# A change to a kernel

A Trainium2 kernel in raw Bass. Each change is traced through the code before it is run; then its result is given, and at the end why.

## The inputs

From the reference program:

~~~python
D_MODEL = 2048
BATCH = 1
SEQ = 256
DEPTH = 1
ATTN_WIDTH = D_MODEL // 2
ATTN_HEAD_DIM = 128
ATTN_HEADS = ATTN_WIDTH // ATTN_HEAD_DIM
DILATED_BRANCHES = ((128, 1), (512, 4), (2048, 16))
ROPE_THETA = 500000.0
ROPE_DIM = ATTN_HEAD_DIM // 4
HG_WIDTH = D_MODEL - ATTN_WIDTH
HG_EXPAND = 128
HG_HEADS = HG_WIDTH // HG_EXPAND
HG_CHUNK = 64
MIX_WIDTH = ATTN_WIDTH + HG_WIDTH
IN_COLS = 3 * ATTN_WIDTH + 4 * HG_WIDTH
D_FF = 4 * D_MODEL
N_MOD = 6
EPS = 1e-6
N_MIXERS = 3
SB_HEADS = 16
SB_HEAD_DIM = D_MODEL // SB_HEADS
SB_WIDTH = SB_HEADS * SB_HEAD_DIM
Q_BLOCK = 128
GM_CHUNK = 128
GM_GROUPS = 16
GM_WIDTH = D_MODEL
GM_GROUP_DIM = GM_WIDTH // GM_GROUPS
SSD_INNER = 2 * D_MODEL
SSD_HEAD_DIM = 64
SSD_HEADS = SSD_INNER // SSD_HEAD_DIM
SSD_GROUPS = 8
SSD_HPG = SSD_HEADS // SSD_GROUPS
SSD_STATE = 128
SSD_CONV = 4
SSD_CHUNK = 128
SSD_CONV_DIM = SSD_INNER + 2 * SSD_GROUPS * SSD_STATE
SSD_PROJ = SSD_INNER + SSD_CONV_DIM + SSD_HEADS
def setup_inputs(seed=0):
    out = dict(first_inputs(seed))
    for name, value in second_inputs(seed + 1).items():
        if name != "x":
            out[name + "_2"] = value
    return out
def setup_inputs(seed=0):
    import zlib
    import numpy as np
    out = dict(_drawn_inputs(seed))
    spreads = {}
    factors = {'norm1_w': 4.108,
     'q_norm_w': 8.0,
     'k_norm_w': 8.0,
     'attn_out_norm_w': 4.353,
     'hg_lb_logits': 6.899,
     'hg_norm_w': 6.569,
     'norm_mix_g_2': 4.396,
     'norm_mlp_g_2': 3.654,
     'sb_q_norm_g_2': 8.0,
     'sb_k_norm_g_2': 8.0}
    for name, (base, spread) in spreads.items():
        noise = np.random.default_rng([zlib.crc32(name.encode()), seed]).standard_normal(out[name].shape)
        drawn = base * np.exp(spread * noise) if base else spread * noise
        out[name] = __import__('jax').numpy.asarray(drawn.astype(out[name].dtype))
    for name, factor in factors.items():
        out[name] = (out[name] * factor).astype(out[name].dtype)
    return out
~~~

## The kernel

This version passes the check below. Parts that the changes do not touch are left out, as marked.

~~~python
from contextlib import ExitStack
import concourse.bass as bass
import numpy as np
from concourse import mybir
F32 = mybir.dt.float32
F32R = mybir.dt.float32r
I32 = mybir.dt.int32
U8 = mybir.dt.uint8
ALU = mybir.AluOpType
ACT = mybir.ActivationFunctionType
AX_X = mybir.AxisListType.X
P = 128
S, D = 256, 2048
T = S // P
KT = D // P
NC_ = 512
CH = 4
HD = 128
GH = NC_ // HD
AW = D // 2
HW = D - AW
NU = 4 * D // NC_
EPS = 1e-6
# ... lines 24 to 27 left out
HG_GROUPS, AT_GROUPS, SB_GROUPS = HW // NC_, AW // NC_, D // NC_
PROJ0 = 0
OUT0 = PROJ0 + 4 * HG_GROUPS + 3 * AT_GROUPS
# ... lines 31 to 44 left out
OUT_ORDER = WO_ORDER = [(b, k) for b in range(3) for k in (0, 1, 2)] + [(b, 3) for b in range(3)] + [(3, k) for k in range(4)]
QUARTERS = 4
AT0_ORDER = [(b, k) for k in range(QUARTERS) for b in range(3)]
HEAD = 3 * (QUARTERS - 1)
PAIRS = KT // 2
QW = NC_ // 2
LOADS_AFTER = {(0, 5): (0,), (0, 7): (1,)}
for _g in range(1, QUARTERS):
# ... lines 53 to 61 stand in the diff
    return [n for q in ada_pieces(slot) if q % KT == KT - 1 for n in (2 * (q // KT), 2 * (q // KT) + 1)]
FIRST = (0, 1, 2, 3, 4, 5)
WIDE, NARROW, TAIL, NEXT = (6, 7, 4, 5, 2, 3), (6, 7), (2, 3, 7, 4, 5), (6, 7, 2, 3, 0, 1)
# ... lines 65 to 68 left out
MIX_JOBS = 2 + HG_GROUPS + 2 * AT_GROUPS
POWER_OF = {0: 1, 1: 2 + 2 * AT_GROUPS, 3: MIX_JOBS + 3, 5: MIX_JOBS + 4 + 2 * SB_GROUPS}
# ... lines 71 to 76 left out
def build(nc, a, out):
    ctx = ExitStack()
    with ctx:
        def sb(name, shape, dt=F32, c=ctx):
            return c.enter_context(nc.sbuf_tensor(name, shape, dt))
        def sem(name):
            return ctx.enter_context(nc.semaphore(name))
        X = sb("X", [P, T, D])
# ... lines 85 to 88 left out
        ident, ones = sb("ident", [P, P]), sb("ones", [P, P])
# ... lines 90 to 112 left out
        QN, KN, GN = (sb(n, [P, T, NC_], c=over) for n in ("QN", "KN", "GN"))
        qT, bT, kT, E0 = (sb(n, [P, GH, S], c=over) for n in ("qT", "bT", "kT", "E0"))
        AM = sb("AM", [P, 3, GH, P], c=over)
# ... lines 116 to 123 left out
        ACC = sb("ACC", [P, T, D])
# ... lines 125 to 137 left out
        VN = V1[:, :, 0:NC_]
# ... lines 139 to 142 left out
        mod_rows = setup[:, 2816:2816 + 2 * QW].rearrange("p (a n) -> p a n", a=2)
        c_rows = setup[:, 3328:3328 + KT]
        xT = X[:, :, :].rearrange("p t (i s) -> p i t s", s=S)
        PS = ctx.enter_context(nc.psum_tensor("PS", [P, 8, NC_], F32))
# ... lines 147 to 152 left out
        ada_used, ada_sum, arg_rdy = sem("ada_used"), sem("ada_sum"), sem("arg_rdy")
# ... lines 154 to 157 left out
        ring_used, sel_rdy, mod_mm, mod_rdy = (sem(n) for n in ("ring_used", "sel_rdy", "mod_mm", "mod_rdy"))
        sum_rdy, rstd_rdy = sem("sum_rdy"), sem("rstd_rdy")
        y_rdy, x_done, row_rdy = sem("y_rdy"), sem("x_done"), sem("row_rdy")
        g_rdy, a_tr, a_hi, a_lo = sem("g_rdy"), sem("a_tr"), sem("a_hi"), sem("a_lo")
# ... lines 162 to 169 left out
        s_mm, s_max, p_exp, p_rdy, pT_mm, pT_rdy, pv_mm, pv_out = (
# ... lines 171 to 177 left out
        def bank(i, lo=0, hi=NC_):
            return PS[:, i, lo:hi]
        def heads_t(tile, i):
            return tile[:, 2 * i:2 * i + 2, :].rearrange("p h s -> p (h s)")
        def split_hi(act, B, j):
            act.wait_ge(raw_in[j], 16 * (B + 1))
            if not isinstance(B, int) or B >= 1:
                act.wait_ge(chunk_done, 4 * (B - 1) + j + 1)
            act.activation(w_hi[:, j, :, :], raw[:, j, :, :], ACT.Copy).then_inc(hi_rdy, 1)
        def split_lo(dve, B, j):
            dve.wait_ge(hi_rdy, 4 * B + j + 1)
            dve.tensor_tensor(w_lo[:, j, :, :], raw[:, j, :, :], w_hi[:, j, :, :].bitcast(F32),
                              ALU.subtract).then_inc(lo_rdy, 1)
        def chunk(pe, B, j, pair, hi, lo, start, stop, between=None, tokens=range(T), half=None, turned=None):
            pe.wait_ge(lo_rdy, 4 * B + j + 1)
            if turned is not None:
                for i in range(CH // 2):
                    pe.wait_ge(a_lo, turned + i + 1)
                    for t in range(T):
                        for k in (2 * i, 2 * i + 1):
                            h, l = hi(k, t), lo(k, t)
                            first, last = start and k == 0, stop and k == CH - 1
                            pe.matmul(bank(pair + t), h, w_hi[:, j, k, :], start=first, stop=False)
                            pe.matmul(bank(pair + t), h, w_lo[:, j, k, :], start=False, stop=False)
                            mm = pe.matmul(bank(pair + t), l, w_hi[:, j, k, :], start=False, stop=last)
                return mm.then_inc(chunk_done, 1)
            for t in tokens:
                for k in range(CH):
                    h, l = hi(k, t), lo(k, t)
                    first, last = start and k == 0, stop and k == CH - 1
                    pe.matmul(bank(pair + t), h, w_hi[:, j, k, :], start=first, stop=False)
                    pe.matmul(bank(pair + t), h, w_lo[:, j, k, :], start=False, stop=False)
                    mm = pe.matmul(bank(pair + t), l, w_hi[:, j, k, :], start=False, stop=last)
# ... lines 211 to 217 left out
        def square_chunk(pe, B0, order, pos, take, between=None, tokens=range(T), turned=None):
# ... lines 219 to 231 left out
        def a_chunk(pe, B, j, pair, turned=None, tokens=range(T)):
# ... lines 233 to 235 left out
        def turn_pe(pe, n, src, steps=ALL, first=0, banks=WIDE):
            for pos, i in enumerate(steps):
# ... lines 238 to 241 left out
                for q in range(4):
                    kt, t = 2 * i + q // 2, q % 2
                    mm = pe.transpose(bank(banks[pos % len(banks)], P * q, P * q + P), src[:, t, kt * P:kt * P + P], ident[:, :])
# ... lines 245 to 254 left out
        def turn_act(act, n, g, s=None, tmp=None, steps=ALL, first=0, banks=WIDE, norm=None, between=None):
# ... lines 256 to 259 left out
            for pos, i in enumerate(steps):
# ... lines 261 to 266 left out
                if s is not None and pos >= 2:
                    act.wait_ge(a_lo, KT // 2 * n + first + pos - 1)
# ... lines 269 to 277 left out
                ins.then_inc(a_hi, 1)
                if between and pos in between:
                    between[pos]()
        def turn_dve(dve, n, g, s=None, tmp=None, steps=ALL, first=0, banks=WIDE, between=None):
            dve.drain()
            for pos, i in enumerate(steps):
                dve.wait_ge(a_hi, KT // 2 * n + first + pos + 1)
# ... lines 285 to 302 left out
        def half_pe(pe, steps):
            for step in steps:
# ... lines 305 to 308 left out
                for q in range(CH):
                    c = P * (CH * i + q)
                    mm = pe.transpose(bank(NEXT[step % len(NEXT)], P * q, P * q + P), ACC[:, t, c:c + P], ident[:, :])
                mm.then_inc(a_tr, 1)
        def half_act(act, step):
# ... lines 314 to 321 left out
            act.activation(half_of(A_hi, step), SQ[:, step % 2, :].rearrange("p (k s) -> p k s", s=P), ACT.Copy).then_inc(a_hi, 1)
        def half_dve(dve, step):
            dve.wait_ge(a_hi, KT + step + 1)
            dve.tensor_tensor(half_of(A_lo, step), SQ[:, step % 2, :].rearrange("p (k s) -> p k s", s=P),
                              half_of(A_hi, step).bitcast(F32), ALU.subtract).then_inc(a_lo, 1)
# ... lines 327 to 330 left out
        def rsqrt(dve, w, mul, add, meanwhile=None):
            dve.drain()
            dve.tensor_scalar(ssq[:, 0:w], ssq[:, 0:w], mul, add, ALU.mult, ALU.add).then_inc(sum_rdy, 1)
            jobs.n += 1
            if meanwhile:
                meanwhile()
            dve.wait_ge(rstd_rdy, jobs.base + jobs.n)
# ... lines 338 to 344 left out
        def _(sp):
            def load(B, j, src):
                if isinstance(B, int) and B == 0 and j == 2:
                    sp.wait_ge(sum_rdy, 1)
                if not isinstance(B, int) or B >= 1:
                    sp.wait_ge(lo_rdy, 4 * (B - 1) + j + 1)
                sp.dma_start(raw[:, j, :, :], src).then_inc(raw_in[j], 16)
# ... lines 352 to 357 left out
            def load_pair(g, i):
                n = PAIRS * g + i
                if n >= CH:
                    sp.wait_ge(ada_used, n - CH + 1)
                for k in range(2):
                    sp.dma_start(ada_raw[:, n % CH, D // 2 * k:D // 2 * (k + 1)].rearrange("p (s n) -> p s n", s=2),
                                 ada[:, 2 * i + k, 0:2, NC_ * g:NC_ * (g + 1)]).then_inc(ada_in[n % CH], 16)
            for g in range(QUARTERS):
                for i in range(PAIRS):
                    load_pair(g, i)
                    if (g, i) == (0, 1):
                        sp.dma_start(X[:, :, :], a["x"].rearrange("a (t p) d -> p (a t) d", p=P)).then_inc(x_in, 16)
                    for n in LOADS_AFTER.get((g, i), ()):
# ... lines 371 to 378 stand in the diff
            for slot in range(CH * 2):
                for q in ada_pieces(slot):
                    ada_load(q)
# ... lines 382 to 387 left out
            def square(B0, w, order, ada):
                v = w.rearrange("a (j k p) (b n) -> p (a j) k b n", j=CH, p=P, n=NC_)
                for pos, (b, k) in enumerate(order):
# ... lines 391 to 395 left out
                    if ada and pos == CH * 3:
                        sp.wait_ge(ring_used, 8 * ADA_EARLY)
                        sp.dma_start(X[:, :, :], a["x"].rearrange("a (t p) d -> p (a t) d", p=P)).then_inc(x_in, 16)
            def mlp(m, M, w1, w2, gates):
# ... lines 400 to 408 left out
                def move_blocks(U):
                    sp.wait_ge(h_blk, U + 1)
                    for a_ in range(P // BLK):
                        sp.dma_start(H_from[a_], RE_from[BLK * a_:BLK * (a_ + 1), :, :]).then_inc(h_out, 16)
                    sp.wait_ge(h_out, 16 * (P // BLK) * (U + 1))
                    sp.dma_start(SQ_flat, H_spill).then_inc(h_in, 16)
                def gate_rows(k, half):
                    if not isinstance(k, int):
                        sp.wait_ge(gate_w_used, k - 1)
                    sp.dma_start(gate_w[:, half, :], ada_g[:, k, GATE2, :]).then_inc(gate_w_in[half], 16)
                up(M, 0)
                first = KT // 2 + 1 if gates else 2
# ... lines 421 to 428 left out
                if gates:
# ... lines 430 to 436 left out
                    sp.wait_ge(gate_w_used, KT - 1)
                    sp.dma_start(gate_w[:, 0, :], a["b_ada"][0:1, GATE2 * D:(GATE2 + 1) * D].to_broadcast([P, D])).then_inc(gate_w_in[0], 16)
# ... lines 439 to 448 left out
            sp.dma_start(wq_b[:, 0:1], a["sb_q_norm_g_2"].rearrange("a (p b) -> (a p) b", b=1)).then_inc(sbw_in, 16)
            sp.dma_start(wk_b[:, 0:1], a["sb_k_norm_g_2"].rearrange("a (p b) -> (a p) b", b=1)).then_inc(sbw_in, 16)
# ... lines 451 to 457 left out
            for b in range(D // NC_ - 1):
                cols = slice(NC_ * b, NC_ * b + NC_)
                sp.wait_ge(acc_read, 4 * 2 * NU + 2 * 2 - 3 + b)
                sp.dma_start(v_out[:, :, cols], X[:, :, cols]).then_inc(stored, 16)
            cols = slice(D - NC_, D)
            for t in range(T):
                sp.wait_ge(acc_read, 4 * 2 * NU + 2 * 2 + t)
                sp.dma_start(v_out[:, t, cols], X[:, t, cols]).then_inc(stored, 16)
            sp.wait_ge(stored, 16 * (D // NC_ + 1))
# ... lines 467 to 516 left out
        def _(act):
# ... lines 518 to 608 left out
            def at_own(n, B0, s, by_row=False):
                steps = at_steps(n)
                if s == steps["square"][0]:
                    if by_row:
                        act.wait_ge(row_rdy, 1)
                        act.wait_ge(sbw_in, 32)
                    act.wait_ge(chunk_done, 4 * B0 + steps["square"][0])
                    from_pair(QN, 0, ACT.Square, by_row).then_inc(sq_act, 1)
                if s == steps["square"][1]:
                    act.wait_ge(chunk_done, 4 * B0 + steps["square"][1])
                    from_pair(KN, 1, ACT.Square, by_row).then_inc(sq_act, 1)
                if s == steps["copy"][0]:
                    act.wait_ge(n_tr, 2 * n + 1)
                    if isinstance(n, int) and n == 0:
                        act.wait_ge(w_rdy, 1)
                    else:
                        act.wait_ge(s_mm, 4 * n)
                    for i in range(2):
                        c = act.activation(heads_t(qT, i), bank(q_bank(n) + i), ACT.Copy, scale=wq_b[:, 0:1] if by_row else w_cols[:, 0:1])
                    c.then_inc(pair_read[0], 1)
                if s in steps["norm"] and not by_row:
                    which = steps["norm"].index(s)
                    norm_rows(n, which, (QN, KN)[which])
                if s == steps["copy"][1]:
                    act.wait_ge(n_tr, 2 * n + 2)
                    for i in range(2):
                        c = act.activation(heads_t(kT, i), bank(2 + i), ACT.Copy, scale=wk_b[:, 0:1] if by_row else w_cols[:, 1:2])
                    c.then_inc(pair_read[1], 1)
            E0f = E0[:, :, :].rearrange("p h s -> p (h s)")
            AMf = AM[:, :, :, :].rearrange("p r h s -> p (r h s)")
# ... lines 639 to 642 left out
            def at_stage(n, B0, s, stick):
                if s == 0 and not stick:
                    act.wait_ge(chunk_done, 4 * (B0 + 3))
                    if n:
                        act.wait_ge(pv_mm, 4 * n)
                    act.activation(V1_heads[:, :, :, 0:HD], PS[:, 4:6, :].rearrange("p t (h d) -> p t h d", d=HD),
                                   ACT.Copy).then_inc(pair_read[2], 1)
                if not stick and s >= 4 and s % 2 == 0 and s <= 2 * GH + 2:
                    h = s // 2 - 2
                    act.wait_ge(rl_rdy, 4 * n + h + 1)
                    for t in range(T):
                        c0 = (HD + 1) * t
                        ins = act.activation(MIX[:, t, NC_ * n + HD * h:NC_ * n + HD * (h + 1)], bank(7, c0, c0 + HD), ACT.Copy,
                                             scale=rl[:, h % 2, t:t + 1])
                    ins.then_inc(pv_out, 1)
                if s >= 2 and s % 2 == 0 and s <= 2 * GH:
                    h = s // 2 - 1
                    if stick:
                        act.wait_ge(s_mm, 4 * n + h + 1)
                        act.activation(E0f[:, 0:384], bank(6, 0, 384), ACT.Abs)
                        act.drain()
                        act.activation(E0f[:, 0:384], E0f[:, 0:384], ACT.Exp, scale=-1.0)
                        act.drain()
                        act.activation(E0f[:, 0:384], E0f[:, 0:384], ACT.Ln, bias=one_c[:, 0:1]).then_inc(p_exp, 1)
                    else:
                        act.wait_ge(s_max, 4 * n + h + 1)
                        act.wait_ge(pT_mm, 4 * n + h)
                        act.activation(E0f[:, 384:512], E0f[:, 0:128], ACT.Exp, bias=nmx[:, h % 2, 0:1], scale=-1.0)
                        act.activation(E0f[:, 512:768], E0f[:, 128:384], ACT.Exp, bias=nmx[:, h % 2, 1:2],
                                       scale=-1.0).then_inc(p_rdy, 1)
                if s >= 3 and s % 2 == 1 and s <= 2 * GH + 1:
                    h = (s - 3) // 2
                    if stick:
                        act.wait_ge(arg_rdy, 4 * (n - AT_GROUPS) + h + 1)
                        act.activation(AMf[:, 0:384], AMf[:, 0:384], ACT.Exp).then_inc(pT_rdy, 1)
                    else:
                        act.wait_ge(pT_mm, 4 * n + h + 1)
                        act.activation(AMf[:, 0:384], bank(7, 0, 384), ACT.Copy).then_inc(pT_rdy, 1)
# ... lines 681 to 683 left out
            def modulate(i):
# ... lines 685 to 692 left out
                act.activation(A_hi[:, 2 * i:2 * i + 2, :].rearrange("p k s -> p (k s)"), turned[:, i % 2, :],
                               ACT.Copy).then_inc(a_hi, 1)
# ... lines 695 to 715 left out
                        turn_act(act, 1, gmix, **mix_part(s - 12))
            def tail(n, B0, stick, turn, g, steps, B, splits):
                at_stage(n, B0, 0, stick)
# ... lines 719 to 724 stand in the diff
                act.wait_ge(gate_mm, n + 1)
                act.activation(dst, bank(4 + b % 2), ACT.Copy).then_inc(gate_rdy, 1)
            hg_stage(1, OUT0 - 4, 0)
            for pos in range(OUT_EARLY - 1):
                for l in OUT_WIDE.get(pos, ()):
                    wide_copy(1, l)
                if pos == OUT_EARLY - 2:
                    hg_stage(1, OUT0 - 4, 11)
# ... lines 733 to 739 left out
            def mlp(m, M):
                def relu(B, U, pair):
# ... lines 742 to 744 left out
                    if m == 0:
                        act.activation(RE[:, :, :], PS[:, pair:pair + 2, :], ACT.Relu).then_inc(relu_rdy, 1)
# ... lines 747 to 754 left out
                def turn(U, par):
# ... lines 756 to 794 left out
            for b in (2, 3):
                split_hi(act, QKV0, b)
                turn_act(act, 3, colB[:, RB["nmix"][0]:RB["nmix"][0] + KT], banks=(6, 7) if b else (0, 1), **block_steps(b))
            def sb_group(g, first):
                B0 = QKV0 + 3 * g
                for s in range(12):
                    if not first:
                        at_stage(AT_GROUPS + g - 1, B0 - 3, s, True)
# ... lines 803 to 809 stand in the diff
            tail(AT_GROUPS + SB_GROUPS - 1, WO0 - 3, True, 4, one_c, EARLY4, WO0, 2 * CH)
            turn_act(act, 4, one_c, steps=LATE4, first=len(EARLY4), banks=NARROW)
            for j in range(CH):
                split_hi(act, WO0 + 3, j)
            for b in range(4):
                split_hi(act, MLP1, b)
# ... lines 816 to 818 left out
        def _(dve):
# ... lines 820 to 864 left out
            dve.tensor_tensor(lbt[:, 8:16], colB[:, l0 + 8:l0 + 16], lbt[:, 16:24], ALU.subtract).then_inc(dve_const, 1)
# ... lines 866 to 893 left out
            def first_root():
# ... lines 895 to 899 left out
                dve.tensor_scalar(ssq[:, 0:T], ssq[:, 0:T], 1.0 / D, EPS, ALU.mult, ALU.add).then_inc(sum_rdy, 1)
# ... lines 901 to 925 left out
            def step_modulation(g):
                r0, kts = RA["norm1"][0] + 4 * g, slice(4 * g, 4 * g + 4)
                d()
                dve.wait_ge(ada_used, PAIRS * (g + 1))
# ... lines 930 to 936 stand in the diff
                dve.scalar_tensor_tensor(out=g1[:, kts], in0=mod[:, SCALE1, kts], scalar=1.0, in1=colA[:, r0:r0 + 4],
                                         op0=ALU.add, op1=ALU.mult).then_inc(g_rdy, 1)
            def modulate_low(i):
                dve.wait_ge(a_hi, i + 1)
                dve.tensor_tensor(A_lo[:, 2 * i:2 * i + 2, :].rearrange("p k s -> p (k s)"), turned[:, i % 2, :],
                                  A_hi[:, 2 * i:2 * i + 2, :].rearrange("p k s -> p (k s)").bitcast(F32), ALU.subtract).then_inc(a_lo, 1)
# ... lines 943 to 992 left out
            def ada_adds(slot):
                for q in ada_pieces(slot):
                    ada_sums(q)
            def ada_collects(slot):
                for done in ada_collected(slot):
                    ada_collect(done, ada_acc[:, done // 2 % 2, done % 2, :])
            def ada_slot(slot):
                ada_adds(slot)
                ada_collects(slot)
            def wide(tile):
                return tile.rearrange("p t (h d) -> p (t h) d", d=HD)
            def hg_own(g, B0, s):
# ... lines 1005 to 1008 left out
                if s == 14:
                    dve.wait_ge(f_rdy, g + 1)
                    dve.wait_ge(pair_read[1], AT_GROUPS + 3 * g + 2)
# ... lines 1012 to 1027 left out
            def gate_mul(g):
                dve.wait_ge(g_sig, g + 1)
                dve.tensor_tensor(GN[:, :, :], PS[:, 2:4, :], GN[:, :, :], ALU.mult).then_inc(pair_read[1], 1)
# ... lines 1031 to 1048 left out
            def hg_stage(g, B0, s):
# ... lines 1050 to 1056 left out
                if s == 11:
                    dve.wait_ge(o_sq, g + 1)
                    m = hg_cols(g)
                    heads = m.rearrange("p t (h d) -> p t h d", d=HD)
# ... lines 1061 to 1068 stand in the diff
            def turn_heads(n, which, tile):
                dve.wait_ge(n_mul, 2 * n + which + 1)
                v = tile[:, :, :].rearrange("p t (h d) -> p t h d", d=HD)
                x1, x2 = v[:, :, :, 0:HALF], v[:, :, :, HALF:2 * HALF]
                c1, s2, c2, s1 = (rope[:, which, i, :].rearrange("p (t f) -> p t f", t=T).unsqueeze(2)
                                  .to_broadcast([P, T, GH, HALF]) for i in range(4))
# ... lines 1075 to 1080 left out
            def head_norm(n, which, tile, b, scale2, rotate, by_row, meanwhile):
                dve.wait_ge(sq_act, 2 * n + which + 1)
                dve.tensor_reduce(ssq[:, 0:8], wide(tile[:, :, :]), AX_X, ALU.add)
                if rotate:
                    d()
                    if meanwhile:
                        meanwhile()
                    dve.tensor_scalar(ssq[:, 0:8], ssq[:, 0:8], scale2 / HD, scale2 * EPS, ALU.mult, ALU.add).then_inc(sum_rdy, 1)
                    jobs.n += 1
                    return
                rsqrt(dve, 8, scale2 / HD, scale2 * EPS, meanwhile)
                if by_row:
                    r = rstd[:, 0:8].rearrange("p (t h) -> p t h", t=T)
                    dve.tensor_tensor(r, r, row_r[:, :].unsqueeze(2).to_broadcast([P, T, GH]), ALU.mult)
# ... lines 1095 to 1103 stand in the diff
                    turn_heads(n, 0, QN)
                    return
                if rotate and s in steps["norm"]:
                    which = steps["norm"].index(s)
                    turn_heads(n, which, (QN, KN)[which])
                if s == steps["square"][0]:
                    head_norm(n, 0, QN, 0, 1.0 / SCALE ** 2, rotate, not rotate, None if rotate else meanwhile)
                if s == steps["square"][1]:
                    head_norm(n, 1, KN, 2, 1.0, rotate, not rotate, None if rotate else meanwhile)
            E0f = E0[:, :, :].rearrange("p h s -> p (h s)")
# ... lines 1114 to 1120 stand in the diff
                    dve.wait_ge(pv_mm, 4 * n + h + 1)
                    if stick:
                        dve.tensor_copy(MIX[:, :, col(h)], bank(7, 0, 2 * HD).rearrange("p (t d) -> p t d", t=T)).then_inc(pv_out, 1)
                    else:
                        if 4 * n + h > 1:
                            dve.wait_ge(pv_out, 4 * n + h - 1)
                        sums = bank(7, 0, 2 * (HD + 1)).rearrange("p (t e) -> p t e", t=T)[:, :, HD]
                        dve.reciprocal(rl[:, h % 2, :], sums).then_inc(rl_rdy, 1)
                if s >= 2 and s % 2 == 0 and s <= 2 * GH:
                    h = s // 2 - 1
                    if stick:
                        dve.wait_ge(p_exp, 4 * (n - AT_GROUPS) + h + 1)
                        dve.scalar_tensor_tensor(out=E0f[:, 384:768], in0=bank(6, 0, 384), scalar=0.0,
                                                 in1=E0f[:, 0:384], op0=ALU.max, op1=ALU.add)
                        dve.scalar_tensor_tensor(out=AMf[:, 384:768], in0=bank(6, 0, 384), scalar=0.0,
                                                 in1=E0f[:, 0:384], op0=ALU.min, op1=ALU.subtract).then_inc(s_max, 1)
                        d()
                        dve.tensor_tensor(diag(E0f[:, 384:768]), diag(E0f[:, 384:768]),
                                          above[:, :].unsqueeze(1).to_broadcast([P, 2, P]), ALU.mult).then_inc(p_rdy, 1)
                        dve.tensor_tensor(diag(AMf[:, 384:768]), diag(AMf[:, 384:768]),
                                          neg_s[:, :].unsqueeze(1).to_broadcast([P, 2, P]), ALU.add)
                        d()
                    else:
                        dve.wait_ge(s_mm, 4 * n + h + 1)
                        if 4 * n + h:
                            dve.wait_ge(p_rdy, 4 * n + h)
                        for t, (c0, c1_) in enumerate(((0, 128), (128, 384))):
# ... lines 1148 to 1157 stand in the diff
            for i, (kind, idx, B0, nb) in enumerate(groups):
                for s in range(0 if i else HEAD, CH * nb):
                    if i:
# ... lines 1161 to 1163 left out
                        else:
                            at_stage(pi, s, False, None)
# ... lines 1166 to 1177 left out
                    if kind == "hg" and idx == 0:
                        if s == 10:
                            selector(SEL[:, :])
                        if s == 12:
# ... lines 1182 to 1186 left out
                            rsqrt(dve, T, 1.0 / AW, EPS)
                        if s == 14:
                            dve.wait_ge(mod_mm, 1)
                            modulation(GATE1, SHIFT2, 4)
            split_lo(dve, OUT0, CH - 1)
            def tail(n, stick, col, turn, g_, steps, banks, B, splits):
# ... lines 1193 to 1198 stand in the diff
            def gate_block(n, b, sec, dst):
                dve.tensor_tensor(dst.rearrange("p (k c) -> p k c", c=P), ident[:, :].unsqueeze(1).to_broadcast([P, 4, P]),
                                  mod[:, sec, 4 * b:4 * b + 4].unsqueeze(2).to_broadcast([P, 4, P]),
                                  ALU.mult).then_inc(gate_diag, 1)
            def out_block(b):
                dve.wait_ge(gate_rdy, b + 1)
                dve.wait_ge(x_in, 32)
                dve.wait_ge(chunk_done, CH * OUT0 + last_of(OUT_ORDER, b))
# ... lines 1207 to 1232 left out
            ada_adds(CH * OUT0 + 5)
            level_grow(1, 8)
            out_lo(9)
            ada_collects(CH * OUT0 + 5)
            out_lo(10)
# ... lines 1238 to 1245 stand in the diff
            split_lo(dve, OUT0 + 3, 2)
            split_lo(dve, OUT0 + 3, 3)
            out_block(2)
# ... lines 1249 to 1251 left out
            def last_half(t):
                if t == 0:
                    dve.wait_ge(out_half, 1)
                else:
                    dve.wait_ge(chunk_done, CH * (OUT0 + 4))
# ... lines 1257 to 1267 left out
                dve.tensor_scalar(ssq[:, t:t + 1], ssq[:, t:t + 1], 1.0 / D, EPS, ALU.mult, ALU.add).then_inc(sum_rdy, 1)
# ... lines 1269 to 1275 left out
            def mlp(m, M, total):
                def square(U, pair):
# ... lines 1278 to 1299 left out
                def turn(U, par):
                    for t in range(T):
                        dve.wait_ge(h_hi, T * U + t + 1)
                        dve.tensor_tensor(of_token(H_lo, par, t), SQ_turned[:, t], of_token(H_hi, par, t).bitcast(F32),
                                          ALU.subtract).then_inc(h_lo, 1)
# ... lines 1305 to 1310 left out
                def down(B, U, par, pair=None, into=None):
                    for j in range(CH):
# ... lines 1313 to 1315 left out
                        dve.tensor_tensor(ac, ac, PS[:, b:b + 2, :], ALU.add).then_inc(acc_read, 1)
# ... lines 1317 to 1394 left out
            for b in (2, 3):
                split_lo(dve, QKV0, b)
# ... lines 1397 to 1399 left out
            root_of_blocks()
            dve.tensor_copy(row_r[:, :], rstd[:, 0:T]).then_inc(row_rdy, 1)
            def sb_cols(g):
# ... lines 1403 to 1414 stand in the diff
                jobs.base, jobs.n = start_jobs + 2 * (g - 1), 0
                sb_group(g, False)
            jobs.base, jobs.n = 0, start_jobs + 2 * (SB_GROUPS - 1)
            d()
            tail(AT_GROUPS + SB_GROUPS - 1, True, sb_cols(SB_GROUPS - 1), 4, one_c, EARLY4, TAIL, WO0, 2 * CH)
            turn_dve(dve, 4, one_c, steps=LATE4, first=len(EARLY4), banks=NARROW)
            def wo_block(b):
                dve.wait_ge(chunk_done, CH * WO0 + last_of(WO_ORDER, b))
                xs, p = X[:, :, NC_ * b:NC_ * (b + 1)], b % 3
                dve.tensor_tensor(xs, xs, PS[:, 2 * p:2 * p + 2, :], ALU.add).then_inc(pair_read[p], 1)
# ... lines 1425 to 1440 left out
            for b in range(4):
                cols, pb = slice(NC_ * b, NC_ * (b + 1)), pairs[1 + b % 2]
                if b < 3:
                    dve.wait_ge(chunk_done, 4 * (END - 1) + b + 1)
                    dve.tensor_tensor(X[:, :, cols], X[:, :, cols], PS[:, pb:pb + 2, :], ALU.add).then_inc(acc_read, 1)
# ... lines 1446 to 1451 left out
        def _(pe):
# ... lines 1453 to 1457 left out
            def pair_sums(g, i):
                n = PAIRS * g + i
                pe.wait_ge(ada_in[n % CH], 32 * (n // CH + 1))
                for k in (2 * i, 2 * i + 1):
                    for j in range(4):
                        c = 4 * QW * (k % 2) + QW * j
                        mm = pe.matmul(PS[32 * j:32 * j + 32, 6, 0:QW], sc_rep[:, k, :], ada_raw[:, n % CH, c:c + QW],
                                       start=k == 0, stop=k == KT - 1, tile_position=(0, 32 * j))
                mm.then_inc(ada_used, 1)
            def rows_to_columns(g):
                pe.wait_ge(rows_rdy, g + 1)
# ... lines 1469 to 1475 stand in the diff
                for r in range(4):
                    rhs = ada_part[:, n0:n1, :].rearrange("p n (c r) -> p (n c) r", r=4)[:, :, r]
                    mm = pe.matmul(bank(b, 0, 4 * (n1 - n0)), Z[:, 96 - 32 * r:224 - 32 * r], rhs,
                                   start=r == 0, stop=r == 3)
                mm.then_inc(mod_mm, 1)
            def turn_group(src, first_bank):
                for i in range(2):
                    for q in range(4):
                        h, t = 2 * i + q // 2, q % 2
                        mm = pe.transpose(bank(first_bank + i, P * q, P * q + P), src[:, t, HD * h:HD * (h + 1)], ident[:, :])
# ... lines 1486 to 1493 left out
            def hg_stage(g, s):
                if s < NLV:
                    l, b = s, level_bank(s, g)
                    if l == 0:
                        pe.wait_ge(pair_read[0], AT_GROUPS + 3 * g + 3)
                        pe.wait_ge(pair_read[1], AT_GROUPS + 3 * g + 2)
                        if g:
                            pe.wait_ge(a_lo, KT // 2 + 4)
                        else:
                            pe.wait_ge(pv_out, 4 * AT_GROUPS)
                    else:
# ... lines 1505 to 1511 left out
                        else:
                            pe.wait_ge(pair_read[2], AT_GROUPS)
                            pe.wait_ge(mod_rdy, 5)
                    q_ = bT if l else qT
                    for h in range(GH):
                        if WIDTHS[l] == P:
                            mm = pe.matmul(bank(b, P * h, P * h + P), kT[:, h, 0:P], q_[:, h, P:S], start=True, stop=True)
                        else:
                            for t in range(T):
                                cols = slice(P * t, P * t + P)
                                mm = pe.matmul(bank(b + t, P * h, P * h + P), kT[:, h, cols], q_[:, h, cols], start=True, stop=True)
                    mm.then_inc(lv_mm, 1)
                if s == 10:
                    pe.wait_ge(lv_wide, (NLV - NFINE) * (g + 1))
                    pe.wait_ge(pair_read[0], AT_GROUPS + 3 * g + 2)
                    for h in range(GH):
# ... lines 1528 to 1530 left out
                        mm = pe.matmul(bank(7, P * h, P * h + P), AM[:, 1, h, :], VN[:, 1, cols], start=False, stop=True)
                    mm.then_inc(o_mm, 1)
            def at_own(n, s):
                steps = at_steps(n)
                if s == steps["turn"][0]:
                    pe.wait_ge(n_rdy, 2 * n + 1)
                    turn_group(QN, q_bank(n)).then_inc(n_tr, 1)
                if s == steps["turn"][1]:
                    pe.wait_ge(n_rdy, 2 * n + 2)
                    turn_group(KN, 2).then_inc(n_tr, 1)
            E0f = E0[:, :, :].rearrange("p h s -> p (h s)")
            AMf = AM[:, :, :, :].rearrange("p r h s -> p (r h s)")
            def at_stage(n, s, stick):
                if s >= 1 and s % 2 == 1 and s <= 2 * GH - 1:
                    h = s // 2
                    if h == 0:
                        if stick:
                            pe.wait_ge(a_lo, 4 * KT // 2)
                    if not (isinstance(n, int) and n == 0 and h == 0):
                        pe.wait_ge(p_rdy, 4 * n + h)
                    if stick:
                        pe.matmul(bank(6, 0, S), kT[:, h, 0:P], qT[:, h, :], start=True, stop=True)
                        mm = pe.matmul(bank(6, S, S + P), kT[:, h, P:S], qT[:, h, P:S], start=True, stop=True)
                    else:
                        pe.matmul(bank(6, 0, P), qT[:, h, 0:P], kT[:, h, 0:P], start=True, stop=True)
                        mm = pe.matmul(bank(6, P, 3 * P), qT[:, h, P:S], kT[:, h, :], start=True, stop=True)
                    mm.then_inc(s_mm, 1)
                if s >= 2 and s % 2 == 0 and s <= 2 * GH:
                    h = s // 2 - 1
                    pe.wait_ge(p_rdy, 4 * n + h + 1)
                    if not (isinstance(n, int) and n == 0 and h == 0):
                        pe.wait_ge(pv_out, 4 * n + h)
                    if stick:
                        L = E0f[:, 384:768]
                        pe.matmul(bank(7, 0, P), below[:, :], L[:, 0:P], start=True, stop=True)
                        pe.matmul(bank(7, P, S), below[:, :], L[:, P:S], start=True, stop=False)
                        pe.matmul(bank(7, P, S), ones[:, :], L[:, S:S + P], start=False, stop=True)
                        mm = pe.matmul(bank(7, S, S + P), below[:, :], L[:, S:S + P], start=True, stop=True)
                    else:
                        for i in range(3):
                            mm = pe.transpose(bank(7, P * i, P * i + P), E0f[:, 384 + P * i:512 + P * i], ident[:, :])
                    mm.then_inc(pT_mm, 1)
                if s >= 3 and s % 2 == 1 and s <= 2 * GH + 1:
                    h = (s - 3) // 2
                    cols = slice(HD * h, HD * (h + 1))
                    if h == 0:
                        pe.wait_ge(pair_read[2], n + 1)
                    pe.wait_ge(pT_rdy, 4 * n + h + 1)
                    if stick:
                        v0, v1, w = VN[:, 0, cols], VN[:, 1, cols], HD
                    else:
                        v0, v1, w = V1_heads[:, 0, h, :], V1_heads[:, 1, h, :], HD + 1
                        pe.wait_ge(v_ones, 1)
                    pe.matmul(bank(7, 0, w), AMf[:, 0:P], v0, start=True, stop=True)
                    pe.matmul(bank(7, w, 2 * w), AMf[:, P:2 * P], v0, start=True, stop=False)
                    pe.matmul(bank(7, w, 2 * w), AMf[:, 2 * P:3 * P], v1, start=False, stop=True).then_inc(pv_mm, 1)
            def turn(n, src, **parts):
# ... lines 1588 to 1594 left out
            pe.transpose(bank(7, P, P + NRB), setup[0:NRB, P:2 * P], ident[0:NRB, 0:NRB]).then_inc(pe_const, 1)
            for i in (2, 3, 4):
                pair_sums(0, i)
            for i in ALL:
# ... lines 1599 to 1601 left out
                for q in range(4):
                    kt, t = 2 * i + q // 2, q % 2
                    mm = pe.transpose(bank(FIRST[i % len(FIRST)], P * q, P * q + P), X[:, t, kt * P:kt * P + P], ident[:, :])
                mm.then_inc(a_tr, 1)
            for i in range(5, PAIRS):
                pair_sums(0, i)
# ... lines 1608 to 1615 stand in the diff
                    pair_sums(g + 1, i)
                at0_chunk(pe, 3 * g + 2, between=lambda: rows_to_columns(g + 1))
            groups = proj_groups()
            for i, (kind, idx, B0, nb) in enumerate(groups):
                prev_used = list(used)
                for s in range(0 if i else HEAD, CH * nb):
# ... lines 1622 to 1698 left out
            for pos in range(CH * 3, CH * 4):
                mm = square_chunk(pe, OUT0, OUT_ORDER, pos, take, tokens=(0,))
            mm.then_inc(out_half, 1)
# ... lines 1702 to 1783 left out
            pe.wait_ge(pv_out, 4 * (AT_GROUPS + SB_GROUPS))
            turn(4, MIX, steps=LATE4, first=len(EARLY4), banks=NARROW)
            def mlp_turn(b):
# ... lines 1787 to 1789 left out
                turn(5, X, banks=NARROW, **block_steps(b))
            for pos in range(WO_EARLY, CH * 4):
                square_chunk(pe, WO0, WO_ORDER, pos, take, turned=4 * KT // 2 + len(EARLY4) if pos == WO_EARLY else None)
                if pos > CH * 3:
                    mlp_turn(pos - CH * 3 - 1)
# ... lines 1795 to 1801 stand in the diff
def level_bank(l, g):
    return 4 if g == 0 and l in (1, 3, 5) else 6
def proj_groups():
    g = [("at", i, PROJ0 + 3 * i, 3) for i in range(AT_GROUPS)]
    return g + [("hg", i, PROJ0 + 3 * AT_GROUPS + 4 * i, 4) for i in range(HG_GROUPS)]
def proj_columns():
    cols = [part * AW + g * NC_ for g in range(AT_GROUPS) for part in range(3)]
# ... lines 1809 to 1825 left out
~~~

## The check

Each version is built for the chip and then run in the instruction-level simulator with its race detector on. The run must end, and the outputs must be finite and agree with the reference within bounds. A version can fail by a data race, a semaphore race, a deadlock, NaN or inf, wrong values, a read of memory that it has not written, or a refusal by the build. The simulator fills memory that was never written with NaN and refuses most reads of bytes that still belong to an earlier tile.

## Change 1, to the kernel above

~~~diff
--- before.py
+++ after.py
@@ -53,9 +53,10 @@
     LOADS_AFTER.update({(_g, 2): (3 * _g - 1,), (_g, 5): (3 * _g,), (_g, 7): (3 * _g + 1,)})
 HG1_SLOT = CH * (OUT0 - 4)
 LEVEL_SLOTS = (range(HG1_SLOT, HG1_SLOT + 7),) + 2 * (range(CH * OUT0 - 1, CH * OUT0 + 2),) + (range(CH * OUT0 + 3, CH * OUT0 + 4),)
+MORE_SLOTS = (49, 51)
 def ada_pieces(slot):
     def before(x):
-        return max(0, 2 * (x - HEAD)) - sum(v < x for r in LEVEL_SLOTS for v in r)
+        return max(0, 2 * (x - HEAD)) - sum(v < x for r in LEVEL_SLOTS for v in r) + sum(v < x for v in MORE_SLOTS)
     last = 2 * ADA_SLOTS
     return range(min(before(slot), last), min(before(slot + 1), last))
 def ada_collected(slot):
@@ -371,8 +372,9 @@
                         load_at0(n)
             load_at0(CH * 3 - 1)
             ada_b = a["w_ada"].rearrange("a (p k) (b n) -> p (a k) b n", p=P, n=2 * NC_)
-            sp.wait_ge(a_hi, KT // 2)
             def ada_load(q):
+                if q == 0:
+                    sp.wait_ge(a_hi, KT // 2)
                 if q >= CH:
                     sp.wait_ge(ring_used, q - CH + 1)
                 sp.dma_start(ada_ring[:, q % CH, :], ada_b[:, q % KT, D // NC_ + q // KT, :]).then_inc(ring_in[q % CH], 16)
@@ -719,6 +721,8 @@
                 turn_act(act, turn, g, steps=steps, banks=TAIL)
                 for s in range(2, 12):
                     at_stage(n, B0, s, stick)
+                    if s == 2:
+                        split_hi(act, B, CH - 1)
                     if 0 <= s - 3 < splits:
                         split_hi(act, B + 1 + (s - 3) // CH, (s - 3) % CH)
             def gate(n, b, dst):
@@ -803,7 +807,8 @@
                     if s == 11:
                         stick_v(AT_GROUPS + g, B0)
                     at_own(AT_GROUPS + g, B0, s, True)
-                    split_hi(act, B0 + s // CH + 1, s % CH)
+                    if s or not first:
+                        split_hi(act, B0 + (s - 1) // CH + 1, (s - 1) % CH)
             sb_group(0, True)
             with act.Fori(1, SB_GROUPS) as g:
                 sb_group(g, False)
@@ -930,7 +935,7 @@
                 dve.tensor_copy(mod_rows[:, g % 2, :], bank(6, 0, QW)).then_inc(rows_rdy, 1)
                 dve.wait_ge(ada_sum, g + 1)
                 dve.tensor_tensor(mod[:, SHIFT1:GATE1, kts].rearrange("p s (j m) -> p s j m", m=2),
-                                  bank(6, QW, 2 * QW).rearrange("p (m s j r) -> p s j m r", s=2, j=2, r=32)[:, :, :, :, 0],
+                                  bank(7, 0, QW).rearrange("p (m s j r) -> p s j m r", s=2, j=2, r=32)[:, :, :, :, 0],
                                   colA[:, 0:2 * KT].rearrange("p (s k) -> p s k", s=2)[:, :, kts].rearrange("p s (j m) -> p s j m", m=2),
                                   ALU.add).then_inc(mod_rdy, 1)
                 d()
@@ -1061,8 +1066,11 @@
                     dve.tensor_reduce(ssq[:, 0:8].rearrange("p (t h) -> p t h", t=T), heads, AX_X, ALU.add)
                     if g == 0:
                         dve.wait_ge(y_rdy, PIECES_BEFORE[2])
-                    rsqrt(dve, 8, 1.0 / HD, EPS,
-                          lambda: dve.tensor_tensor(m, PS[:, 6:8, :], GN[:, :, :], ALU.mult))
+                    def meanwhile():
+                        dve.tensor_tensor(m, PS[:, 6:8, :], GN[:, :, :], ALU.mult)
+                        if g:
+                            ada_adds(CH * OUT0 + 6)
+                    rsqrt(dve, 8, 1.0 / HD, EPS, meanwhile)
                     d()
                     dve.tensor_tensor(heads, heads, rstd[:, 0:8].rearrange("p (t h) -> p t h", t=T).unsqueeze(3)
                                       .to_broadcast([P, T, GH, HD]), ALU.mult).then_inc(o_out, 1)
@@ -1095,9 +1103,8 @@
                     d()
                 dve.tensor_tensor(wide(tile[:, :, :]), wide(PS[:, b:b + 2, :]),
                                   rstd[:, 0:8].unsqueeze(2).to_broadcast([P, 8, HD]), ALU.mult).then_inc(n_rdy, 1)
-            def at_own(n, B0, s, rotate):
+            def at_own(n, B0, s, rotate, meanwhile=None):
                 steps = at_steps(n)
-                meanwhile = lambda: split_lo(dve, B0 + s // CH + 1, s % CH)
                 if isinstance(n, int) and n == 0 and s == steps["norm"][0]:
                     dve.wait_ge(rstd_rdy, 2)
                     head_norm(n, 1, KN, 2, 1.0, rotate, not rotate, lambda: dve.wait_ge(n_mul, 1))
@@ -1114,7 +1121,7 @@
             AMf = AM[:, :, :, :].rearrange("p r h s -> p (r h s)")
             def diag(x):
                 return x.rearrange("p (b c) -> p b c", c=P)[:, 0:3:2, :]
-            def at_stage(n, s, stick, col):
+            def at_stage(n, s, stick, col, argued=False):
                 d()
                 if s >= 4 and s % 2 == 0 and s <= 2 * GH + 2:
                     h = s // 2 - 2
@@ -1148,10 +1155,11 @@
                             ins = dve.tensor_tensor_reduce(E0f[:, c0:c1_], bank(6, c0, c1_), maskadd[:, c0:c1_], -1.0, -NEG,
                                                            ALU.add, ALU.min, nmx[:, h % 2, t:t + 1])
                         ins.then_inc(s_max, 1)
-                if stick and s >= 3 and s % 2 == 1 and s <= 2 * GH + 1:
-                    h = (s - 3) // 2
-                    dve.wait_ge(pT_mm, 4 * n + h + 1)
-                    dve.tensor_tensor(AMf[:, 0:384], AMf[:, 384:768], bank(7, 0, 384), ALU.subtract).then_inc(arg_rdy, 1)
+                if stick and s >= 3 and s % 2 == 1 and s <= 2 * GH + 1 and not argued:
+                    stick_arg(n, (s - 3) // 2)
+            def stick_arg(n, h):
+                dve.wait_ge(pT_mm, 4 * n + h + 1)
+                dve.tensor_tensor(AMf[:, 0:384], AMf[:, 384:768], bank(7, 0, 384), ALU.subtract).then_inc(arg_rdy, 1)
             d()
             dve.memset(V1_heads[:, :, :, HD:HD + 1], 1.0).then_inc(v_ones, 1)
             groups = proj_groups()
@@ -1193,6 +1201,8 @@
                 turn_dve(dve, turn, g_, steps=steps, banks=banks)
                 for s in range(2, 12):
                     at_stage(n, s, stick, col)
+                    if s == 2:
+                        split_lo(dve, B, CH - 1)
                     if 0 <= s - 3 < splits:
                         split_lo(dve, B + 1 + (s - 3) // CH, (s - 3) % CH)
                 d()
@@ -1238,8 +1248,7 @@
             hg_stage(1, OUT0 - 4, 11)
             turn_dve(dve, 1, gmix, **mix_part(3))
             out_lo(11)
-            ada_slot(CH * OUT0 + 6)
-            ada_slot(CH * OUT0 + 7)
+            ada_collects(CH * OUT0 + 6)
             for b in range(2):
                 split_lo(dve, OUT0 + 3, b)
                 out_block(b)
@@ -1403,12 +1412,17 @@
                 return lambda h: bass.ds(NC_ * g + HD * h, HD)
             def sb_group(g, first):
                 B0 = QKV0 + 3 * g
+                n = AT_GROUPS + g
                 for s in range(12):
+                    def meanwhile():
+                        split_lo(dve, B0 + (s - 1) // CH + 1, (s - 1) % CH)
+                        if not first:
+                            stick_arg(n - 1, (s - 2) // 2)
                     if not first:
-                        at_stage(AT_GROUPS + g - 1, s, True, sb_cols(g - 1))
-                    at_own(AT_GROUPS + g, B0, s, False)
-                    if s not in (4, 8):
-                        split_lo(dve, B0 + s // CH + 1, s % CH)
+                        at_stage(n - 1, s, True, sb_cols(g - 1), s in (5, 9))
+                    at_own(n, B0, s, False, meanwhile)
+                    if s not in (4, 8) and (s or not first):
+                        split_lo(dve, B0 + (s - 1) // CH + 1, (s - 1) % CH)
             sb_group(0, True)
             start_jobs = jobs.n
             with dve.Fori(1, SB_GROUPS) as g:
@@ -1469,7 +1483,7 @@
                 if g:
                     pe.wait_ge(mod_rdy, g)
                 for m in range(2):
-                    mm = pe.transpose(bank(6, QW + P * m, QW + P * m + P), mod_rows[:, g % 2, P * m:P * m + P], ident[:, :])
+                    mm = pe.transpose(bank(7, P * m, P * m + P), mod_rows[:, g % 2, P * m:P * m + P], ident[:, :])
                 mm.then_inc(ada_sum, 1)
             def mod_columns(n0, n1, Z, b=6):
                 pe.wait_ge(sel_rdy, 1)
@@ -1608,8 +1622,11 @@
             rows_to_columns(0)
             pe.wait_ge(xT_rdy, KT // 2)
             for g in range(QUARTERS - 1):
+                early = 2 if g else 1
+                for i in range(early):
+                    pair_sums(g + 1, i)
                 at0_chunk(pe, 3 * g)
-                for i in range(3):
+                for i in range(early, 3):
                     pair_sums(g + 1, i)
                 at0_chunk(pe, 3 * g + 1)
                 for i in range(3, PAIRS):
@@ -1795,7 +1812,7 @@
             mlp(1, MLP1)
 def at_steps(n):
     if isinstance(n, int) and n == 0:
-        return {"square": (10, 11), "norm": (11, 12), "turn": (11, 12), "copy": (13, 13)}
+        return {"square": (10, 11), "norm": (11, 12), "turn": (12, 12), "copy": (13, 13)}
     return {"square": (4, 8), "norm": (5, 9), "turn": (9, 11), "copy": (10, 11)}
 def q_bank(n):
     return 6 if isinstance(n, int) and n == 0 else 0
~~~

### Trace

1. Hunks in order.
 - Piece schedule: `MORE_SLOTS = (49, 51)` adds one ada piece at each of two slots.
 - SP: the `a_hi` wait moves into `ada_load(q)` at q == 0.
 - ACT tail: `split_hi(act, B, 3)` is added at s == 2.
 - ACT `sb_group`: splits move one slot later.
 - DVE `step_modulation`: reads bank 7 [0:256] in place of bank 6 [256:512].
 - DVE `hg_stage` 11: `ada_adds(CH*OUT0+6)` runs inside `rsqrt`.
 - DVE `at_own`: `meanwhile` becomes a parameter; `at_stage` gains `argued`; `stick_arg` is factored out.
 - DVE tail: matching `split_lo` at s == 2.
 - DVE end of OUT: two `ada_slot` calls become `ada_collects(+6)`.
 - DVE `sb_group`: shifted splits, and `stick_arg` inside `meanwhile`.
 - PE: transposes go to bank 7; one or two `pair_sums` are issued before `at0_chunk(3g)`.
 - `at_steps(0)`: the Q turn moves from 11 to 12.

2. Piece counts. AT_GROUPS = HG_GROUPS = 2, OUT0 = 14, HEAD = 9, CH*OUT0 = 56. The level slots are 40..46 once, 55..57 twice and 59 once. New `before`: 49→73, 50→76, 51→78, 52→81, 55→87, 56..58→87, 59→89, 60→90, 61→92, 62→94, 63→96. The loads begin at column block 4, and GATE1, SHIFT2 and SCALE2 span 6 blocks of 16 pieces, so 96 is the expected total; the old formula reached 96 at x = 64. Are two pieces lost with `ada_slot(+7)`? No: slot 62 now holds 94 and 95, slot 63 is empty, and slots 60 and 61 hold 90..93. Collection 95 falls in slot 62, which `ada_collects(CH * OUT0 + 6)` covers.

3. Three pieces in a slot. Slot 51 holds 78, 79, 80 and crosses from block 4 to block 5. The accumulator index is `done // 2 % 2`, parity 0 for block 4 and 1 for block 5, so adding piece 80 before collecting block 4 does not touch it. The ring has 4 slots; `ada_load(80)` waits `ring_used` 77, already reached at slot 50. No cycle arises from three pieces.

4. `ada_adds(62)` inside `rsqrt`. Pieces 92 and 93 are added earlier by `ada_adds(CH * OUT0 + 5)`, so order holds. Loads 94 and 95 wait `ring_used` 91 and 92, already posted. SP must not be blocked behind the X reload at pos 12. The exact SP slot line is left out; the last pieces moved a slot earlier, while the DVE has already done `out_lo(10)`. The reload's `ring_used` target now arrives sooner. `if g:` restricts the add to group 1, whose stage 11 is issued once. `m` is bound before the closure.

5. The moved `a_hi` wait. Slots 0..7 give `before` = 0, so the first piece is 0 at slot 9, and it carries the wait. What else lost it? Weight loads after `load_at0(11)` wait `lo_rdy` 9 or more; split of chunk 8 waits `chunk_done` 5, which follows earlier activation chunks. Pieces 1..3 follow piece 0 on SP, whose sequencer wait precedes their issue. Lines 382 to 387 are left out.

6. Bank 6 and early sums. `pair_sums(g+1, 0)` writes bank 6 [0:256] with `start` right after `rows_to_columns(g)`. Its only remaining DVE reader is `dve.tensor_copy(mod_rows..., bank(6, 0, QW)).then_inc(rows_rdy, 1)`, and PE waited `rows_rdy` g+1 inside `rows_to_columns`. The other read is on bank 7 now, so PE writing bank 6 beside it is a different bank, which the Trainium skill's PSUM page requires. For g = 1, 2 the `between` call of the previous pass gives the same wait.

7. Bank 7 reuse. Transposes for g+1 wait `mod_rdy` g+1, posted by the read of g. At g = 0, columns 128.. held the constant transpose (`pe_const`). Is it read yet? The DVE uses `colB` for `lbt` before `step_modulation`, so that copy precedes its `rows_rdy`. `FIRST` uses banks 0..5. The next visible user is `turn_group(QN, 6)` on banks 6 and 7, waiting `n_rdy` 1, posted by DVE after `step_modulation(3)`. The view has 2·2·2·32 = 256 columns, all written by two transposes.

8. Load deadlock. SP order: load 0 after (0,5), load 1 after (0,7), then (1,0). Pair (1,0) is n = 8 and waits `ada_used` 5, met by the group 0 sums. PE then runs chunk 0. At g = 1, (2,0) waits 13 and (2,1) waits 14; load 4 ahead of them waits `lo_rdy` 1, needed by chunk 0 anyway. At g = 2, load 7 precedes (3,0) and waits `lo_rdy` 4, needed by chunk 3, already run. No cycle.

9. Q turn at 12. Slot 12 previously hosted the K turn and slot 13 both ACT copies. At 12 both `if`s fire, Q first: `n_tr` 1 then 2. Q goes to banks 6/7, K to 2/3, and `n_rdy` 2 was already required there. The copy waits are unchanged.

10. Shifted splits. s = 0: (−1)//4+1 = 0, j = 3, so chunk (B0,3). s = 1: (B0+1,0). s = 4: (B0+1,3). s = 8: (B0+2,3). s = 11: (B0+3,2). The next group's s = 0 gives (B0+3,3). The first group skips s = 0, since (QKV0,3) is split by `for b in (2, 3)`. After the last group the tail splits (WO0,3) at s = 2, then (WO0+1,0) at s = 3. ACT and DVE sequences match, so `hi_rdy` 4B+j+1 stays cumulative. PE chunk s = 3 needs (B0,3), split at s = 0; chunk s = 4 needs (B0+1,0), split at s = 1.

11. Could the tail deadlock? PE's tail lines are left out. (WO0,3) needs only ACT and DVE to pass s = 2, which needs `s_mm` from PE's s = 1; ACT's old demand for the chunk at pos 3 came at s = 6. Nothing printed forces a cycle.

12. `stick_arg` in `meanwhile`. s = 4 gives h = 1, s = 8 gives h = 3, exactly those skipped by `s in (5, 9)`. It waits `pT_mm` 4n+h+1; PE issues that at even s after `p_rdy` and `pv_out`, both posted by DVE `at_stage` at the same s, before `at_own`. Overwriting AMf[0:384] while PE reads h−1? At s = 4 DVE has waited `pv_mm` 4n+1, and at s = 8, 4n+3. AMf[384:768] is drained by the trailing `d()`. Bank 7's next PE write waits `pT_rdy`, after ACT, after `arg_rdy`.

13. Does `meanwhile` block on ACT? `split_lo` needs ACT's split at the end of s = 4, whose waits include `s_mm` and `chunk_done` 4·B0+4; `sum_rdy` is already posted before it, so a root placed on either side is served. The rotating path passes None, so the default is safe.

14. Weighing. No printed line yields a race, stall or wrong count. The riskiest new access is `pair_sums(g+1, 0)` over bank 6 directly after the column transposes, closed by `pe.wait_ge(rows_rdy, g + 1)` with the bank 7 move. Remaining doubt lies in the unseen PE tail and SP lines. The forecast is a pass.

Verdict before the run: it passes the check (chance of passing: 84 in 100).

### Result

The version passed the check. It also gave the right result on a Trainium2 chip.

## Why change 1 passed

A near version failed with a data race:

~~~text
PsumBankConflict: PSUM bank conflict (core 0): PE WRITE(PS) and the earlier DVE READ(PS) both use PSUM bank 6, partitions 0-31, and nothing orders them: the earlier instruction is DVE instruction #65 and engine PE is only synchronized with DVE instructions through #64.
Prior Instruction I-2671 : DVE TensorTensor wait:S[ada_sum]>=1 out=[dt.float32@mod_set:[[96, 128], [16, 2], [1, 4]]] in=[dt.float32@PS_set+3328:[[4096, 128], [32, 4], [128, 2]], dt.float32@colA_set:[[128, 128], [16, 2], [1, 4]]] op=AluOpType.add  update:S[mod_rdy]++1
[cut]
~~~

From that version to this one:

~~~diff
--- before.py
+++ after.py
@@ -936,5 +936,5 @@
                 dve.wait_ge(ada_sum, g + 1)
                 dve.tensor_tensor(mod[:, SHIFT1:GATE1, kts].rearrange("p s (j m) -> p s j m", m=2),
-                                  bank(6, QW, 2 * QW).rearrange("p (m s j r) -> p s j m r", s=2, j=2, r=32)[:, :, :, :, 0],
+                                  bank(7, 0, QW).rearrange("p (m s j r) -> p s j m r", s=2, j=2, r=32)[:, :, :, :, 0],
                                   colA[:, 0:2 * KT].rearrange("p (s k) -> p s k", s=2)[:, :, kts].rearrange("p s (j m) -> p s j m", m=2),
                                   ALU.add).then_inc(mod_rdy, 1)
@@ -1484,5 +1484,5 @@
                     pe.wait_ge(mod_rdy, g)
                 for m in range(2):
-                    mm = pe.transpose(bank(6, QW + P * m, QW + P * m + P), mod_rows[:, g % 2, P * m:P * m + P], ident[:, :])
+                    mm = pe.transpose(bank(7, P * m, P * m + P), mod_rows[:, g % 2, P * m:P * m + P], ident[:, :])
                 mm.then_inc(ada_sum, 1)
             def mod_columns(n0, n1, Z, b=6):
~~~

The delicate place is the first sum of each later quarter. The PE now issues `pair_sums(g + 1, 0)` before `at0_chunk(pe, 3 * g)`, at g = 0 with only the `xT_rdy` wait between it and `rows_to_columns(0)`, writing `PS[32 * j:32 * j + 32, 6, 0:QW]`. Its wait, `pe.wait_ge(rows_rdy, g + 1)`, covers only the DVE's `tensor_copy(mod_rows...)`. The DVE's next PS read, behind `ada_sum`, posts `mod_rdy`, which the PE waits for only in the next `rows_to_columns`.

In the near version that read was `bank(6, QW, 2 * QW)`. The message shows it: DVE TensorTensor, `ada_sum>=1`, `PS_set+3328`, which is 6·512 + 256, so bank 6, column 256. It is instruction #65, and the PE is ordered only through #64, likely the `rows_rdy` copy. The PE write is cut from the message; partitions 0-31 and bank 6 fit `pair_sums(1, 0)` with j = 0, likely.

The columns are disjoint (0..255 against 256..511), but the rule, from the message and the Trainium skill's PSUM page, goes by bank and quadrant. Here the transposes and the read both use bank 7: `bank(7, P * m, P * m + P)` and `bank(7, 0, QW)`. Bank 6's last DVE reader is then the copy that `rows_rdy` orders. In the kernel before, `at0_chunk(pe, 3 * g)` stood between, and its waits likely gave the order; its body is not printed.

The trace in hindsight. The forecast was right. Step 6 decided it: "Its only remaining DVE reader" is the copy behind `rows_rdy`, and the near version's message confirms what the bank 6 read would have met.

Recounting gives the same 73, 76, 78, 81, 87, 89, 90, 92, 94, 96 in step 2, and h = 1 and 3 in step 12.

Steps 4, 5, 7 and 11 rested partly on left-out lines: the SP slot order, the chunks' dependence on `a_hi`, who reads the constant transpose in bank 7, and the PE's tail. The passing run settles these for this schedule, in the simulator and on the chip. Step 13 worked out only s = 4; s = 8 was left to the same argument.

To carry over. When PE writes to a PSUM bank are issued earlier, list every other engine's reads and writes of the same bank and quadrant, disjoint columns included, and check that a semaphore the PE waits for is posted, for each such engine, by the last of them, by a later compute instruction or drain of that engine, or by another engine after it has waited for one of these. If it is posted by an earlier one, as `rows_rdy` is, put the later read in another bank, or have the PE also wait for what the later read posts, here `mod_rdy`.
